# A change to a kernel

A Trainium2 kernel in raw Bass. Each change is traced through the code before it is run; then its result is given, and at the end why.

## The inputs

From the reference program:

~~~python
D_MODEL = 1024
BATCH = 1
SEQ = 512
DEPTH = 1
F32 = jnp.float32
EPS = 1e-6
MEM_LEN = 256
GRID_W = 64
CONV_W = 3
ML_HEADS = 4
ML_HEAD_DIM = 128
ML_WIDTH = ML_HEADS * ML_HEAD_DIM
ML_CHUNK = 64
NA_HEADS = 8
NA_HEAD_DIM = 64
NA_WIDTH = NA_HEADS * NA_HEAD_DIM
NA_WIN_ROWS_MAX = 8
NA_WIN_COLS = 16
XA_HEADS = 4
XA_HEAD_DIM = 128
XA_WIDTH = XA_HEADS * XA_HEAD_DIM
N_BRANCHES = 3
D_FF = 2816
IN_SPLITS = (ML_WIDTH, ML_WIDTH, ML_WIDTH, ML_WIDTH, 4 * ML_HEADS, 3 * NA_WIDTH, XA_WIDTH, N_BRANCHES * D_MODEL)
IN_WIDTH = sum(IN_SPLITS)
NEG_INIT = -1e30
DEPTH_2 = 2
N_A = DEPTH_2 // 2
N_B = DEPTH_2 - N_A
N_HEADS = 16
HEAD_DIM = D_MODEL // N_HEADS
Q_BLOCK = 128
_drawn_inputs = setup_inputs
def setup_inputs(seed=0):
    out = dict(first_inputs(seed))
    for name, value in second_inputs(seed + 1).items():
        if name != "x":
            out[name + "_2"] = value
    return out
def setup_inputs(seed=0):
    import zlib
    import numpy as np
    out = dict(_drawn_inputs(seed))
    spreads = {}
    factors = {'b_ml_igate': 8.0,
     'b_ml_conv': 7.156,
     'ml_norm_g': 2.826,
     'na_rpb': 5.397,
     'mem_norm_g': 8.0,
     'b_merge_gate': 8.0,
     'b_ffn_conv': 4.186,
     'attn_norm_2': 3.394,
     'ffn_norm_2': 5.395,
     'kv_norm_2': 28.728,
     'k_norm_2': 32.707,
     'q_norm_2': 27.253}
    for name, (base, spread) in spreads.items():
        noise = np.random.default_rng([zlib.crc32(name.encode()), seed]).standard_normal(out[name].shape)
        drawn = base * np.exp(spread * noise) if base else spread * noise
        out[name] = __import__('jax').numpy.asarray(drawn.astype(out[name].dtype))
    for name, factor in factors.items():
        out[name] = (out[name] * factor).astype(out[name].dtype)
    return out
~~~

## The kernel

This version passes the check below. Parts that the changes do not touch are left out, as marked.

~~~python
import numpy as np
import concourse.bass as bass
from concourse import mybir
F32 = mybir.dt.float32
F32R = mybir.dt.float32r
ALU = mybir.AluOpType
ACT = mybir.ActivationFunctionType
AX = mybir.AxisListType
P = 128
D = 1024
KB = D // P
S = 512
TB = S // P
M = 256
MB = M // P
# ... lines 16 to 18 left out
UW = KB * P
EPS = 1e-6
NEG = -1e30
ML_H, XA_H, FA_PAIRS, NA_PAIRS = 4, 4, 8, 4
# ... lines 23 to 31 left out
COL, NCOL = {}, 0
for _n, _w in _COLS:
    COL[_n] = NCOL
    NCOL += _w
SLOTS = []
for _n in range(4):
    SLOTS.append((("memk", _n), None))
for _n in range(4):
    SLOTS.append((("memv", _n), None))
for _n in range(4):
    SLOTS.append((("xq", _n), None))
for _j, _un in enumerate((("naq", 0), ("nak", 0), ("nav", 0), ("gate", 0), None, None, None, None)):
    SLOTS.append((_un, ("xa", _j // 4, _j % 4)))
for _p in range(3):
    for _s, _un in enumerate((("naq", _p + 1), ("nak", _p + 1), ("nav", _p + 1), None)):
# ... lines 47 to 57 stand in the diff
BIAS_AFTER = {("naq", 0): 0, ("naq", 1): 1, ("naq", 3): 2, ("mlq", 0): 3}
STEPS = [s for _, s in SLOTS if s is not None and s[0] in ("xa", "na")]
# ... lines 60 to 96 stand in the diff
    def fixed(name, shape, dt=F32):
# ... lines 98 to 103 left out
    X = fixed("X", [P, KB, S])
    XH = fixed("XH", [P, KB, S], F32R)
    XL = fixed("XL", [P, KB, S], F32R)
    RAW = fixed("RAW", [P, NSLOT, UW])
    WH = fixed("WH", [P, NSLOT, UW], F32R)
    WL = fixed("WL", [P, NSLOT, UW], F32R)
    R = fixed("R", [P, S])
    RM = fixed("RM", [P, M])
    SS = fixed("SS", [P, S])
    SQ = fixed("SQ", [P, S])
    TA = fixed("TA", [P, S])
    TC = fixed("TC", [P, S])
    TD = fixed("TD", [P, S])
    TE = fixed("TE", [P, S])
    ONES = fixed("ONES", [P, P])
    BLK = fixed("BLK", [P, P])
    IDN = fixed("IDN", [P, P])
    LO = fixed("LO", [P, P])
    UP = fixed("UP", [P, P])
    PAR = fixed("PAR", [P, NCOL])
    HB = fixed("HB", [P, 24])
    UT = fixed("UT", [P, TB, 64])
    EPSC = fixed("EPSC", [P, 2])
    GE = fixed("GE", [P, KB])
# ... lines 128 to 133 left out
    def at(name, kib, shape, dt=F32):
        n = 4
        for d in shape[1:]:
            n *= d
        assert kib * 1024 + n <= 91 * 1024
        return nc.alloc_sbuf_tensor_at(name, shape, dt, offset=zone + int(kib * 1024))
    NM = at("NM", 90, [P, 2, P])
    Y = at("Y", 0, [P, 12, S])
    MEMT = at("MEMT", 0, [P, KB, M])
    SX = at("SX", 24, [P, 2, S])
    PT = at("PT", 28, [P, 2, S])
    PB = at("PB", 32, [P, 3, S])
    ZERO = at("ZERO", 32, [P, M])
    GU = at("GU", 34, [64, 2, S])
    Q = at("Q", 38, [P, 2, S])
    K = at("K", 42, [P, 2, S])
    V = at("V", 46, [P, 2, TB, P])
    SO = at("SO", 50, [P, 2, S])
    XQ = at("XQ", 38, [P, 4, S])
    MK = at("MK", 46, [P, 4, M])
    MV = at("MV", 50, [P, MB, 4 * P])
    GT = at("GT", 54, [64, 4, S])
    UE = at("UE", 54, [P, ML_H, 4, S])
    MH = at("MH", 62, [P, KB, M], F32R)
    ML = at("ML", 70, [P, KB, M], F32R)
    QN = at("QN", 62, [P, 2, S])
# ... lines 160 to 166 stand in the diff
    GL = at("GL", 72, [P, KB, S], F32R)
# ... lines 168 to 173 left out
    FV = at("FV", 40, [P, 2, TB, P])
    FG = at("FG", 44, [P, 2, S])
    FX = at("FX", 48, [P, 2, S])
    FP = at("FP", 52, [P, 2, S])
    CB = at("CB", 56, [P, 2, 2, S])
    FY = at("FY", 64, [P, KB, S])
# ... lines 180 to 185 stand in the diff
    TRB = bank[4:6]
    OB = bank[6:8]
    NB = bank[7]
    gates_d = nc.dram_tensor("gates_scratch", [2, 64, S], F32, kind="Internal").ap()
    fc_d = nc.dram_tensor("forget_scratch", [16, S], F32, kind="Internal").ap()
    sem = nc.alloc_semaphore
    raw_full = [sem(f"raw_full{s}") for s in range(NSLOT)]
# ... lines 193 to 199 stand in the diff
    epi_done, half_act, v_src, v_ready = sem("epi_done"), sem("half_act"), sem("v_src"), sem("v_ready")
    extra_full = sem("extra_full")
    s_full, s_read, mx_ready, p_exp, p_ready = (sem(n) for n in ("s_full", "s_read", "mx_ready", "p_exp", "p_ready"))
# ... lines 203 to 205 left out
    gate_dve, gate_act, gates_out, ue_in = sem("gate_dve"), sem("gate_act"), sem("gates_out"), sem("ue_in")
    e_arg, e_ready, ms_full, ms_read, mp_ready, mpv_done, nd_free = (
        sem(n) for n in ("e_arg", "e_ready", "ms_full", "ms_read", "mp_ready", "mpv_done", "nd_free"))
    h_ready, h_sq, h_sum, h_rs, y_arg, y_done = (sem(n) for n in ("h_ready", "h_sq", "h_sum", "h_rs", "y_arg", "y_done"))
    yh_ready, y_ready = sem("yh_ready"), sem("y_ready")
    mg_arg, mg_act, mrg, mrg_hi, mrg_lo = (sem(n) for n in ("mg_arg", "mg_act", "mrg", "mrg_hi", "mrg_lo"))
    conv_ready, glu_ready, ff_ready, ffh_ready, ffl_ready = (
        sem(n) for n in ("conv_ready", "glu_ready", "ff_ready", "ffh_ready", "ffl_ready"))
# ... lines 214 to 219 left out
        sem(n) for n in ("fs_full", "fs_read", "fmx", "fp_exp", "fp_ready", "ft_full", "ft_out", "fpv", "fo_free",
                         "fy"))
    oh_ready, ol_ready = sem("oh_ready"), sem("ol_ready")
    out_done = sem("out_done")
    def col(name, n=0, rows=slice(0, P)):
        return PAR[rows, bass.ds(COL[name] + n, 1)]
    def blk(t, n):
        return t[:, bass.ds(n, 1), :].rearrange("p o s -> p (o s)")
# ... lines 228 to 230 left out
    def _(sp):
        def load(u0, j, i, per, src, width):
            s = (u0 + j) % NSLOT
            if u0 + j >= NSLOT:
                sp.wait_ge(lo_ready, i * per + (u0 + j - NSLOT + 1))
            sp.dma_start(RAW[:, s, 0:width], src).then_inc(raw_full[s], 16)
# ... lines 237 to 240 left out
        def stream_down(name, w):
            with sp.Fori(0, 2) as i:
                for j in range(12):
                    k0 = sum(DOWN_KC[:j % 3]) * P
# ... lines 245 to 256 stand in the diff
                    sp.wait_ge(unit_done, 8)
                if p >= 2:
                    sp.wait_ge(s_read, 2 * (SIDX[("na", p - 2, 3)] + 1))
                sp.dma_start(BN[:, p % 2, :, :, :], A["rpb"][p, :, :, :, :]).then_inc(bias_in[p % 2], 16)
            heads = {("mlq", 1): (0,), ("mlq", 2): (1, 2, 3)}.get(UNITS[u], ())
            if heads:
# ... lines 263 to 265 left out
                else:
                    sp.wait_ge(o_free, 2 + 4)
                for h in heads:
# ... lines 269 to 281 stand in the diff
        stream_down("down0", A["w_down0"])
# ... lines 283 to 287 left out
        for p in range(FA_PAIRS + 1):
            for j in range(4):
                if p < FA_PAIRS:
                    load(U["fa"], 4 * p + j, 0, 0, A["w_fa"][4 * p + j, :, :], UW)
                if p >= 1 and j == 0:
                    pp = p - 1
                    if pp == 0:
                        sp.wait_ge(fc_out, 16)
                    if pp >= 2:
                        sp.wait_ge(fs_read, 8 * (pp - 1))
# ... lines 298 to 308 left out
    def _(pool):
        def lo(u0, j, i, per):
            s = (u0 + j) % NSLOT
            pool.wait_ge(hi_ready, i * per + (u0 + j + 1))
            nc.gpsimd.tensor_tensor(WL[:, s, :], RAW[:, s, :], WH[:, s, :].bitcast(F32), ALU.subtract)\
                .then_inc(lo_ready, 1)
        def los(name, iters, per):
            with pool.Fori(0, iters) as i:
                for j in range(per):
                    lo(U[name], j, i, per)
# ... lines 319 to 338 left out
        for u in range(NATT):
            lo(0, u, 0, 0)
            if UNITS[u] in BIAS_AFTER:
# ... lines 342 to 349 left out
                for half in range(2):
                    r = BN[64 * half:64 * half + 64, p % 2, :, :, :].rearrange("p a m j -> p (a m) j")
                    high = r[:, :, 16:64]
                    nc.gpsimd.affine_select(out=high, in_=high, compare_op=ALU.is_ge, fill=NEG, base=7 - 16,
# ... lines 354 to 360 stand in the diff
        los("ain", 6, 4)
# ... lines 362 to 370 left out
    def _(act):
        A_ = nc.scalar.activation
        def hi(u0, j, i, per):
            if not isinstance(i, int) or u0 + j + i * per < NUNITS:
                s = (u0 + j) % NSLOT
                act.wait_ge(raw_full[s], i * (16 * per // NSLOT) + 16 * ((u0 + j) // NSLOT + 1))
                if u0 + j >= NSLOT:
                    act.wait_ge(unit_done, i * per + (u0 + j - NSLOT + 1))
                A_(WH[:, s, :], RAW[:, s, :], ACT.Copy).then_inc(hi_ready, 1)
        AHEAD = 3
        def split(src, n, name, g, dst, width=S):
            c = SPL[name] + n
            if not (isinstance(c, int) and c == 0):
                act.wait_ge(split_ready, c)
            A_(SQ[:, 0:width], src, ACT.Square)
# ... lines 386 to 418 stand in the diff
                for j in range(2):
# ... lines 420 to 428 left out
            if st and st[0] in ("ml", "end") and st[1] >= 1:
                h = st[1] - 1
                if st[2] == 2:
                    act.wait_ge(h_ready, h + 1)
                    A_(SQ[:], FI[:, 0, :], ACT.Square).then_inc(h_sq, 1)
                if st[2] == 3:
                    act.wait_ge(h_sum, h + 1)
# ... lines 436 to 455 stand in the diff
                act.dma_start(gates_d[0, :, :], GU[:, 0, :]).then_inc(gates_out, 16)
                act.dma_start(gates_d[1, :, :], GU[:, 1, :]).then_inc(gates_out, 16)
            if st and st[0] in ("xa", "na"):
                g = SIDX[st]
                nk = M if st[0] == "xa" else S
                for j in range(2):
# ... lines 462 to 464 left out
                    A_(PT[:, j, 0:nk], TRB[j][:, 0:nk], ACT.Copy).then_inc(t_out, 1)
        for n in range(12):
            act.wait_ge(y_ready, n + 1)
# ... lines 468 to 484 stand in the diff
                    if not (at_end and j + AHEAD >= per):
# ... lines 486 to 499 left out
            else:
                with act.Fori(0, iters) as i:
                    body(i, False)
                act.wait_ge(split_ready, SPL[name] + KB)
                if name == "down0":
                    act.wait_ge(fin_sum, 1)
                    A_(TD[:], bank[6][:], ACT.Ln, scale=1.0 / D, bias=EPSC[:, 1:2])
                    act.wait_ge(norm_sum, NORM[name] + 1)
                    act.drain()
# ... lines 509 to 546 left out
        for p in range(FA_PAIRS + 1):
            for s in range(4):
# ... lines 549 to 566 left out
                if p == 0 and s == 0:
                    act.wait_ge(fgate_dve, 1)
                    A_(FC[:, 2, :], FC[:, 2, :], ACT.Abs)
                    act.drain()
# ... lines 571 to 577 stand in the diff
                    act.wait_ge(f_g, p + 1)
                    A_(TE[:], TC[:], ACT.Exp, scale=-1.0).then_inc(f_th, 1)
# ... lines 580 to 597 left out
    @block.vector
    def _(dve):
        v = nc.vector
        def split(src, n, name, g, h, l, width=S, acc=SS):
            dve.wait_ge(sq_ready, SPL[name] + n + 1 if isinstance(n, int) else n + (SPL[name] + 1))
            v.tensor_tensor(acc[:, 0:width], acc[:, 0:width], SQ[:, 0:width], ALU.add)
            v.scalar_tensor_tensor(out=l, in0=src, scalar=g, in1=h.bitcast(F32), op0=ALU.mult,
                                   op1=ALU.subtract).then_inc(split_ready, 1)
        dve.sem_inc(lin_free, 2)
        v.memset(SS[:], 0.0)
        v.memset(TD[:, 0:M], 0.0)
        dve.wait_ge(par_in, 16)
        v.tensor_scalar(HB[:], PAR[:, COL["bmg"]:COL["bmg"] + 24], 0.5, None, ALU.mult)
        ag = PAR[:, COL["ag0"]:COL["ag0"] + KB]
        fin = PAR[:, COL["fin"]:COL["fin"] + KB]
        v.tensor_tensor(ag, ag, fin, ALU.mult)
        v.tensor_tensor(GE[:], fin, fin, ALU.mult)
# ... lines 615 to 626 stand in the diff
                v.tensor_tensor(out_, b[:, 0:in1.shape[1]], in1, ALU.mult).then_inc(lin_free, 1)
# ... lines 628 to 630 left out
        def conv3(c, taps, n, bias, off):
# ... lines 632 to 638 left out
            for k in range(3):
# ... lines 640 to 646 left out
                else:
                    last = v.scalar_tensor_tensor(out=TC[:, 0:S - d], in0=c[:, d:S], scalar=w[k],
# ... lines 649 to 659 stand in the diff
                if m % 4 == 0:
# ... lines 661 to 669 stand in the diff
                nk = M if st[0] == "xa" else S
# ... lines 671 to 717 left out
            if st and st[0] in ("ml", "end") and st[1] >= 1:
# ... lines 719 to 727 stand in the diff
                    v.tensor_tensor(FI[:, 1, :], bank[7][:], FI[:, 1, :], ALU.max)
                    v.tensor_copy(TE[:], bank[4][:])
                    v.tensor_copy(SS[:], bank[6][:]).then_inc(nd_free, 1)
# ... lines 731 to 733 left out
                if s == 2:
                    v.reciprocal(FI[:, 1, :], FI[:, 1, :])
                    dve.drain()
                    v.tensor_tensor(FI[:, 0, :], FI[:, 0, :], TE[:], ALU.mult)
# ... lines 738 to 753 stand in the diff
                trs = [e[0] for e in EXTRA[t]]
                if "tr" in trs:
                    dve.wait_ge(extra_full, extras + trs.index("tr") + 1)
# ... lines 757 to 764 left out
                elif kind in ("memv", "nav", "mlv"):
# ... lines 766 to 772 stand in the diff
                    v.tensor_scalar(GT[:, 0, :], TA[0:64, :], col("gb", 0, slice(0, 64)), None, ALU.add)
                    v.tensor_scalar(TA[64:128, :], TA[64:128, :], col("gb", 0, slice(64, 128)), None, ALU.add)
# ... lines 775 to 797 stand in the diff
                    c = n if kind == "mlq" else 4 + n
                    conv3(TA, ("mlc0", "mlc1", "mlc2"), c, "mlb", -1).then_inc(half_act, 1)
                    halfs += 1
# ... lines 801 to 859 stand in the diff
                v.memset(TC[:], 0.0)
# ... lines 861 to 905 left out
                    v.tensor_tensor(dst[:], LB[(O["ain"] + j) % 2][:], SS[:], ALU.mult).then_inc(lin_free, 1)
# ... lines 907 to 944 left out
        for p in range(FA_PAIRS + 1):
            o0 = O["fa"] + FA_L * p
            for s in range(4):
# ... lines 948 to 968 left out
                if p < FA_PAIRS:
# ... lines 970 to 981 left out
                    dve.wait_ge(unit_done, U["fa"] + 4 * p + s + 1)
                    b = LB[(o0 + (0, 2, 4, 6)[s]) % 2]
# ... lines 984 to 990 stand in the diff
                            v.tensor_tensor_scan(FC[:, 1, :], TE[0:16, :], FC[:, 0, :], 0.0, ALU.mult, ALU.add)\
# ... lines 992 to 1014 left out
    def _(pe):
        mm = nc.tensor.matmul
        def unit(u0, j, i, per, kc, xh, xl, k0, dst, start=True, stop=True, width=S, ready=None, before_last=None):
            s = (u0 + j) % NSLOT
            pe.wait_ge(lo_ready, i * per + (u0 + j + 1))
            for k in range(kc):
                if before_last and k == kc - 1:
                    before_last()
                if ready:
                    pe.wait_ge(ready[0], ready[1] + k + 1)
                w = slice(k * P, (k + 1) * P)
                a, b = xh[:, k0 + k, 0:width], xl[:, k0 + k, 0:width]
                mm(dst[:, 0:width], WH[:, s, w], a, start=start and k == 0, stop=False)
                mm(dst[:, 0:width], WH[:, s, w], b, start=False, stop=False)
                last = mm(dst[:, 0:width], WL[:, s, w], a, start=False, stop=stop and k == kc - 1)
            last.then_inc(unit_done, 1)
        def norm(name, src, width, total):
            pe.wait_ge(split_ready, total)
            if NORM[name]:
                pe.wait_ge(r_ready, NORM[name])
            if name == "down0":
                mm(bank[6][:], ONES[:], TC[:], start=True, stop=True).then_inc(fin_sum, 1)
# ... lines 1037 to 1044 stand in the diff
        def products(st):
# ... lines 1046 to 1081 left out
        for t, (un, st) in enumerate(SLOTS):
# ... lines 1083 to 1110 left out
            if before and before[0] in ("xa", "na"):
# ... lines 1112 to 1131 stand in the diff
                                                   IDN[0:64, 0:64])
# ... lines 1133 to 1138 left out
            if st and st[0] in ("xa", "na"):
                for j in range(2):
                    pe.wait_ge(p_ready, 2 * g + j + 1)
                    if g >= 1:
                        pe.wait_ge(t_out, 2 * g + j - 1)
# ... lines 1144 to 1161 stand in the diff
                    pe.wait_ge(lin_free, i * per + (O[name] + j + 1))
# ... lines 1163 to 1258 left out
def _units(w):
    k, n = w.shape
    return np.ascontiguousarray(w.reshape(k // P, P, n // P, P).transpose(2, 1, 0, 3).reshape(n // P, P, k))
def _cols(v):
    return np.asarray(v).reshape(-1, P).T
def kernel(**inp):
# ... lines 1265 to 1267 left out
    w_in = g["w_in"][0]
    c_ml, c_g, c_na, c_xa, c_mg = 0, 2048, 2064, 3600, 4112
    ml = [_units(w_in[:, c_ml + 512 * k:c_ml + 512 * (k + 1)]) for k in range(4)]
    na = [_units(w_in[:, c_na + 512 * k:c_na + 512 * (k + 1)]) for k in range(3)]
    xq = _units(w_in[:, c_xa:c_xa + 512])
# ... lines 1273 to 1276 left out
    for q, (src, b) in enumerate(((0, bi[0]), (2, bi[1]), (1, bf[0]), (3, bf[1]))):
        wg[:, 32 * q:32 * q + 4] = w_in[:, c_g + 4 * src:c_g + 4 * src + 4]
# ... lines 1279 to 1286 stand in the diff
    def pairs(w, parts):
# ... lines 1288 to 1334 left out
~~~

## The check

Each version is built for the chip and then run in the instruction-level simulator with its race detector on. The run must end, and the outputs must be finite and agree with the reference within bounds. A version can fail by a data race, a semaphore race, a deadlock, NaN or inf, wrong values, a read of memory that it has not written, or a refusal by the build. The simulator fills memory that was never written with NaN and refuses most reads of bytes that still belong to an earlier tile.

## Change 1, to the kernel above

~~~diff
--- before.py
+++ after.py
@@ -47,11 +47,11 @@
         SLOTS.append((_un, ("na", _p, _s)))
 for _s, _un in enumerate(("mlq", "mlk", "mlv", "mlo")):
     SLOTS.append(((_un, 0), ("na", 3, _s)))
-for _h in range(4):
+for _h in range(3):
     for _s, _un in enumerate(("mlq", "mlk", "mlv", "mlo")):
-        SLOTS.append(((_un, _h + 1) if _h < 3 else None, ("ml", _h, _s)))
-for _s in range(4):
-    SLOTS.append((None, ("end", 4, _s)))
+        SLOTS.append(((_un, _h + 1), ("ml", _h, _s)))
+for _q in range(8):
+    SLOTS.append((("mg", _q) if _q < 6 else None, ("ml", 3, _q) if _q < 4 else ("end", 4, _q - 4)))
 UNITS = [u for u, _ in SLOTS if u is not None]
 UIDX = {u: n for n, u in enumerate(UNITS)}
 NATT = len(UNITS)
@@ -60,37 +60,40 @@
 SIDX = {s: n for n, s in enumerate(STEPS)}
 LEV = {}
 VEV = {}
-EXTRA = []
+PRE, EXTRA = [], []
+GATE_T = SLOTS.index((("gate", 0), ("xa", 0, 3)))
 _prev = None
 for _t, (_un, _st) in enumerate(SLOTS):
-    if _un is not None:
-        LEV[_un] = len(LEV)
+    _pre = [("hn", _st[1] - 1)] if _st and _st[0] in ("ml", "end") and _st[1] >= 1 and _st[2] == 3 else []
     _ex = []
-    if _prev is not None and _prev[0] in ("memv", "nav", "mlv", "gate"):
+    if _prev is not None and _prev[0] in ("memv", "nav", "mlv"):
         _ex.append(("tr",) + _prev)
-    if _st is not None and _st[0] in ("ml", "end") and _st[1] >= 1 and _st[2] == 2:
-        _ex.append(("hn", _st[1] - 1))
-    for _e in _ex:
+    if _t == GATE_T + 4:
+        _ex.append(("tr", "gate", 0))
+    for _e in _pre + ([_un] if _un else []) + _ex:
         LEV[_e] = len(LEV)
         if _e[0] == "tr":
             VEV[_e[1:]] = len(VEV)
+    PRE.append(_pre)
     EXTRA.append(_ex)
     _prev = _un
 NL1 = len(LEV)
 U, O = {}, {}
 _u, _o = NATT, NL1
-for _n, _nu, _no in (("merge", 48, 48), ("out", 8, 8), ("up0", 44, 44), ("down0", 24, 8), ("ain", 24, 24),
+for _n, _nu, _no in (("merge", 42, 42), ("out", 8, 8), ("up0", 44, 44), ("down0", 24, 8), ("ain", 24, 24),
                      ("aout", 8, 8), ("up1", 44, 44), ("down1", 24, 8), ("f", 1, 1), ("fa", 32, 0)):
     U[_n], O[_n] = _u, _o
     _u, _o = _u + _nu, _o + _no
+UM, OM = U["merge"] - 6, O["merge"] - 6
 FA_L = 7
 _o = O["fa"] + FA_L * FA_PAIRS
 for _n, _nu, _no in (("bout", 8, 8), ("up2", 44, 44), ("down2", 24, 8)):
     U[_n], O[_n] = _u, _o
     _u, _o = _u + _nu, _o + _no
 NUNITS = _u
-SPL = {"x": 0, "mem": 8, "out": 16, "down0": 24, "aout": 32, "down1": 40, "bout": 48}
-NORM = {"x": 0, "mem": 1, "out": 2, "down0": 3, "aout": 4, "down1": 5, "bout": 6}
+HALF = ("mlq", "mlk", "mlo", "mg")
+SPL = {"mem": 0, "x": 8, "out": 16, "down0": 24, "aout": 32, "down1": 40, "bout": 48}
+NORM = {"mem": 0, "x": 1, "out": 2, "down0": 3, "aout": 4, "down1": 5, "bout": 6}
 def two_blocks(nc, A, out):
     base = (nc.sbuf_base + 63) // 64 * 64
     top = [base]
@@ -160,7 +163,8 @@
     KN = at("KN", 66, [P, 2, S])
     VN = at("VN", 70, [P, 2, TB, P])
     BN = at("BN", 74, [P, 2, 2, 14, GRID])
-    FI = at("FI", 86, [P, 2, S])
+    FI = at("FI", 54, [P, 2, S])
+    EG = at("EG", 76, [P, 6, S])
     YH = at("YH", 24, [P, 12, S], F32R)
     YL = at("YL", 48, [P, 12, S], F32R)
     GH = at("GH", 0, [P, KB, S], F32R)
@@ -180,6 +184,7 @@
     FC = at("FC", 80, [16, 3, S])
     NMR = at("NMR", 86, [P, 2, P], F32R)
     IDR = at("IDR", 87, [P, P], F32R)
+    UE_AT = (0, 3, 2, 1)
     bank = [nc.alloc_psum_tensor(f"bank{b}", [P, S], F32) for b in range(8)]
     LB = bank[0:2]
     SB = bank[2:4]
@@ -193,7 +198,7 @@
     hi_ready, lo_ready, unit_done = sem("hi_ready"), sem("lo_ready"), sem("unit_done")
     lin_free = sem("lin_free")
     par_ready = sem("par_ready")
-    x_in, par_in, mem_in, consts, masks = sem("x_in"), sem("par_in"), sem("mem_in"), sem("consts"), sem("masks")
+    x_in, par_in, mem_in, consts, masks = [sem(f"x_in{h}") for h in range(4)], sem("par_in"), sem("mem_in"), sem("consts"), sem("masks")
     sq_ready, split_ready = sem("sq_ready"), sem("split_ready")
     fin_sum = sem("fin_sum")
     norm_sum, r_ready = sem("norm_sum"), sem("r_ready")
@@ -245,12 +250,12 @@
                     kw = DOWN_KC[j % 3] * P
                     load(U[name], j, i, 12,
                          w[bass.ds(i * 4 + j // 3, 1), :, k0:k0 + kw].rearrange("o p n -> p (o n)"), kw)
-        for h in range(4):
-            sp.dma_start(X[:, 2 * h:2 * h + 2, :], A["x"][:, 2 * h:2 * h + 2, :]).then_inc(x_in, 16)
         sp.dma_start(PAR[:], A["par"]).then_inc(par_in, 16)
         sp.dma_start(MEMT[:], A["mem"]).then_inc(mem_in, 16)
         for u in range(NATT):
             load(0, u, 0, 0, A["w_att"][u, :, :], UW)
+            if u < 4:
+                sp.dma_start(X[:, 2 * u:2 * u + 2, :], A["x"][:, 2 * u:2 * u + 2, :]).then_inc(x_in[u], 16)
             if UNITS[u] in BIAS_AFTER:
                 p = BIAS_AFTER[UNITS[u]]
                 if p == 0:
@@ -269,13 +274,16 @@
                     for g in range(2):
                         for d in range(2):
                             row = gates_d[g, 32 * d + h, :]
-                            sp.dma_start(UE[:, h, 2 * g + d, :], row.partition_broadcast(P)).then_inc(ue_in, 16)
-        with sp.Fori(0, 4) as i:
+                            sp.dma_start(UE[:, UE_AT[h], 2 * g + d, :], row.partition_broadcast(P)).then_inc(ue_in, 16)
+        for j in range(6):
+            c0 = 3 * UW + j % 3 * (UW // 2)
+            load(U["merge"], j, 0, 0, A["w_mrg"][j // 3, :, c0:c0 + UW // 2], UW // 2)
+        with sp.Fori(1, 4) as i:
             for j in range(12):
                 n, r = j // 6, j % 6
                 wd = UW if r < 3 else UW // 2
                 c0 = r * UW if r < 3 else 3 * UW + (r - 3) * wd
-                load(U["merge"], j, i, 12,
+                load(UM, j, i, 12,
                      A["w_mrg"][bass.ds(i * 2 + n, 1), :, c0:c0 + wd].rearrange("o p n -> p (o n)"), wd)
         stream("out", A["w_out"], 2, 4)
         stream("up0", A["w_up0"], 11, 4)
@@ -354,7 +362,11 @@
                                             pattern=[[0, 28], [-1, 48]], channel_multiplier=1)\
                         .then_inc(bias_ready, 1)
                     pool.drain()
-        los("merge", 4, 12)
+        for j in range(6):
+            lo(U["merge"], j, 0, 0)
+        with pool.Fori(1, 4) as i:
+            for j in range(12):
+                lo(UM, j, i, 12)
         los("out", 2, 4)
         los("up0", 11, 4)
         los("down0", 2, 12)
@@ -386,33 +398,37 @@
             A_(dst, src, ACT.Identity, scale=g).then_inc(sq_ready, 1)
         def rstd(name, dst, width, inv):
             act.wait_ge(norm_sum, NORM[name] + 1)
-            A_(SQ[:, 0:width], NB[:, 0:width], ACT.Ln, scale=inv, bias=EPSC[:, 0:1])
+            A_(TE[:, 0:width], NB[:, 0:width], ACT.Ln, scale=inv, bias=EPSC[:, 0:1])
             act.drain()
-            A_(dst, SQ[:, 0:width], ACT.Exp, scale=-0.5).then_inc(r_ready, 1)
+            A_(dst, TE[:, 0:width], ACT.Exp, scale=-0.5).then_inc(r_ready, 1)
         act.wait_ge(par_in, 16)
-        act.wait_ge(x_in, 64)
-        for n in range(KB):
-            split(X[:, n, :], n, "x", col("mix_g", n), XH[:, n, :])
         act.wait_ge(mem_in, 16)
         for n in range(KB):
             split(MEMT[:, n, :], n, "mem", col("mem_g", n), MH[:, n, :], M)
-            if n < 3:
-                hi(0, n, 0, 0)
-        act.wait_ge(consts, 8)
+        def x_split(n):
+            if n % 2 == 0:
+                act.wait_ge(x_in[n // 2], 16)
+            split(X[:, n, :], n, "x", col("mix_g", n), XH[:, n, :])
+        for n in range(AHEAD):
+            hi(0, n, 0, 0)
+        x_split(0)
+        x_split(1)
         act.wait_ge(masks, 1)
-        act.wait_ge(par_ready, 1)
-        A_(GE[:], GE[:], ACT.Ln, bias=EPSC[:, 0:1])
-        act.drain()
-        A_(GE[:], GE[:], ACT.Exp, scale=0.5)
-        act.wait_ge(split_ready, 16)
-        rstd("x", R[:], S, 1.0 / D)
-        act.drain()
         rstd("mem", RM[:], M, 1.0 / D)
-        na_y = 0
         for t, (un, st) in enumerate(SLOTS):
             u = UIDX[un] if un else None
             if un:
                 hi(0, u + AHEAD, 0, 0)
+            if t < 3:
+                x_split(2 * t + 2)
+                x_split(2 * t + 3)
+            if un == ("xq", 0):
+                act.drain()
+                rstd("x", R[:], S, 1.0 / D)
+                act.wait_ge(par_ready, 1)
+                A_(GE[:], GE[:], ACT.Ln, bias=EPSC[:, 0:1])
+                act.drain()
+                A_(GE[:], GE[:], ACT.Exp, scale=0.5)
             if st and st[0] in ("xa", "na"):
                 g = SIDX[st]
                 nk = M if st[0] == "xa" else S
@@ -436,20 +452,25 @@
                     A_(TD[:], TD[:], ACT.Ln, scale=1.0 / P, bias=EPSC[:, 0:1])
                     act.drain()
                     A_(TD[:], TD[:], ACT.Exp, scale=-0.5).then_inc(h_rs, 1)
-            if un and un[0] in ("mlq", "mlk", "mlo"):
-                k = sum(1 for x in UNITS[:u] if x[0] in ("mlq", "mlk", "mlo"))
+            if un and un[0] in HALF:
+                k = sum(1 for x in UNITS[:u] if x[0] in HALF)
                 act.wait_ge(half_act, k + 1)
                 if un[0] == "mlo":
                     A_(SO[:, un[1] % 2, :], TA[:], ACT.Tanh, scale=0.5).then_inc(y_arg, 1)
+                elif un[0] == "mg":
+                    q = un[1]
+                    A_(EG[:, q, :], TA[:], ACT.Tanh, scale=0.5, bias=HB[:, q % 3 * 8 + q // 3:q % 3 * 8 + q // 3 + 1])\
+                        .then_inc(y_arg, 1)
                 else:
                     A_(TA[:], TC[:], ACT.Tanh, scale=0.5).then_inc(y_arg, 1)
-            if un and un[0] == "gate":
+            if t == GATE_T + 1:
                 act.wait_ge(gate_dve, 1)
                 A_(GT[:, 2, :], GT[:, 2, :], ACT.Abs)
                 act.drain()
                 A_(GT[:, 2, :], GT[:, 2, :], ACT.Exp, scale=-1.0)
                 act.drain()
                 A_(GT[:, 2, :], GT[:, 2, :], ACT.Ln, bias=ONES[0:64, 0:1]).then_inc(gate_act, 1)
+            if t == GATE_T + 4:
                 act.wait_ge(gate_dve, 2)
                 A_(GU[:, 1, :], GU[:, 1, :], ACT.Exp, scale=-1.0).then_inc(gate_act, 1)
                 act.wait_ge(gate_act, 2)
@@ -468,17 +489,23 @@
             if n == 0:
                 act.wait_ge(y_done, ML_H)
             A_(YH[:, n, :], Y[:, n, :], ACT.Copy).then_inc(yh_ready, 1)
-        with act.Fori(0, 4) as i:
+        def merged_hi(i, n):
+            act.wait_ge(mrg, i * 2 + (n + 1))
+            A_(blk(GH, i * 2 + n), TA[:], ACT.Copy).then_inc(mrg_hi, 1)
+        for n in range(2):
+            for b in range(3):
+                hi(U["merge"], 3 * n + b + AHEAD, 0, 0)
+            merged_hi(0, n)
+        with act.Fori(1, 4) as i:
             for n in range(2):
                 for b in range(3):
-                    hi(U["merge"], 6 * n + b + AHEAD, i, 12)
-                    act.wait_ge(mg_arg, i * 6 + (3 * n + b + 1))
+                    hi(UM, 6 * n + b + AHEAD, i, 12)
+                    act.wait_ge(mg_arg, i * 6 + (3 * n + b - 5))
                     A_(TC[:] if b == 0 else TD[:] if b == 1 else TE[:], TA[:], ACT.Tanh, scale=0.5,
                        bias=HB[:, bass.ds(i * 2 + (b * 8 + n), 1)]).then_inc(mg_act, 1)
                 for b in range(3):
-                    hi(U["merge"], 6 * n + 3 + b + AHEAD, i, 12)
-                act.wait_ge(mrg, i * 2 + (n + 1))
-                A_(blk(GH, i * 2 + n), TA[:], ACT.Copy).then_inc(mrg_hi, 1)
+                    hi(UM, 6 * n + 3 + b + AHEAD, i, 12)
+                merged_hi(i, n)
         def residual(name, iters, per, outs, gain, last=False, between=None):
             def body(i, at_end):
                 for j in range(per):
@@ -571,7 +598,7 @@
                     A_(FC[:, 2, :], FC[:, 2, :], ACT.Exp, scale=-1.0)
                     act.drain()
                     A_(FC[:, 2, :], FC[:, 2, :], ACT.Ln, bias=ONES[0:16, 0:1]).then_inc(fgate_act, 1)
-                if p == 0 and s == 1:
+                if p == 0 and s == 2:
                     act.wait_ge(fgate_dve, 2)
                     act.dma_start(fc_d[:, :], FC[:, 1, :]).then_inc(fc_out, 16)
                 if p < FA_PAIRS and s == 3:
@@ -615,12 +642,13 @@
         v.tensor_scalar(PAR[:, COL["qn"]:COL["qn"] + 1], PAR[:, COL["qn"]:COL["qn"] + 1], 0.125, None, ALU.mult)
         dve.drain().then_inc(par_ready, 1)
         for n in range(KB):
+            split(MEMT[:, n, :], n, "mem", col("mem_g", n), MH[:, n, :], ML[:, n, :], M, TD)
+            dve.drain()
+        def x_split(n):
             split(X[:, n, :], n, "x", col("mix_g", n), XH[:, n, :], XL[:, n, :])
             dve.drain()
-        for n in range(KB):
-            split(MEMT[:, n, :], n, "mem", col("mem_g", n), MH[:, n, :], ML[:, n, :], M, TD)
-            dve.drain()
-        dve.wait_ge(r_ready, 2)
+        x_split(0)
+        x_split(1)
         def read_lin(ev, out_, in1, scalar=None):
             b = LB[LEV[ev] % 2]
             if scalar is None:
@@ -649,11 +677,14 @@
                                                   in1=TC[:, 0:S - d], op0=ALU.mult, op1=ALU.add)
             return last
         halfs = 0
-        vsrc = 0
         extras = 0
-        pairs = 0
         MC = 0.25 * 128 ** -0.5
         for t, (un, st) in enumerate(SLOTS):
+            if t < 3:
+                x_split(2 * t + 2)
+                x_split(2 * t + 3)
+            if un in (("memk", 0), ("xq", 0)):
+                dve.wait_ge(r_ready, 1 if un[0] == "memk" else 2)
             if st and st[0] == "ml":
                 h, s = st[1], st[2]
                 m = 4 * h + s
@@ -661,9 +692,9 @@
                     dve.wait_ge(ue_in, 64 * (h + 1))
                 if m == 0:
                     dve.wait_ge(t_full, 2 * len(STEPS))
-                v.tensor_scalar(SX[:, 0, P * s:S], UE[:, h, 0, P * s:S], UT[:, s, h:h + 1], 0.0,
+                v.tensor_scalar(SX[:, 0, P * s:S], UE[:, UE_AT[h], 0, P * s:S], UT[:, s, h:h + 1], 0.0,
                                 ALU.subtract, ALU.max)
-                v.tensor_scalar(SX[:, 1, 0:P * (s + 1)], UE[:, h, 1, 0:P * (s + 1)], UT[:, s, 32 + h:33 + h], 0.0,
+                v.tensor_scalar(SX[:, 1, 0:P * (s + 1)], UE[:, UE_AT[h], 1, 0:P * (s + 1)], UT[:, s, 32 + h:33 + h], 0.0,
                                 ALU.subtract, ALU.max).then_inc(e_arg, 1)
             if st and st[0] in ("xa", "na"):
                 g = SIDX[st]
@@ -719,9 +750,9 @@
                 h, s = st[1] - 1, st[2]
                 if s == 0:
                     dve.wait_ge(mpv_done, 4 * h + 4)
-                    v.scalar_tensor_tensor(out=FI[:, 0, :], in0=bank[5][:], scalar=-1.0, in1=UE[:, h, 2, :],
+                    v.scalar_tensor_tensor(out=FI[:, 0, :], in0=bank[5][:], scalar=-1.0, in1=UE[:, UE_AT[h], 2, :],
                                            op0=ALU.mult, op1=ALU.max)
-                    v.scalar_tensor_tensor(out=FI[:, 1, :], in0=bank[7][:], scalar=-1.0, in1=UE[:, h, 3, :],
+                    v.scalar_tensor_tensor(out=FI[:, 1, :], in0=bank[7][:], scalar=-1.0, in1=UE[:, UE_AT[h], 3, :],
                                            op0=ALU.mult, op1=ALU.max)
                     dve.drain()
                     v.tensor_tensor(FI[:, 0, :], bank[5][:], FI[:, 0, :], ALU.max)
@@ -738,16 +769,11 @@
                     v.tensor_tensor(FI[:, 1, :], FI[:, 1, :], SS[:], ALU.mult)
                     dve.drain()
                     v.tensor_tensor(FI[:, 0, :], FI[:, 0, :], FI[:, 1, :], ALU.add).then_inc(h_ready, 1)
-                if s == 3:
-                    dve.wait_ge(h_rs, h + 1)
-                    v.scalar_tensor_tensor(out=FI[:, 0, :], in0=FI[:, 0, :], scalar=col("mlg", h), in1=TD[:],
-                                           op0=ALU.mult, op1=ALU.mult)
-                    dve.drain()
-                    v.scalar_tensor_tensor(out=FI[:, 0, :], in0=SO[:, h % 2, :], scalar=1.0, in1=FI[:, 0, :],
-                                           op0=ALU.add, op1=ALU.mult)
-                    dve.drain()
-                    v.tensor_scalar(Y[:, 4 + h, :], FI[:, 0, :], 0.5, None, ALU.mult).then_inc(y_done, 1)
-                    dve.drain()
+            for e in PRE[t]:
+                extras += 1
+                dve.wait_ge(extra_full, extras)
+                v.tensor_copy(TD[:], LB[LEV[e] % 2][:]).then_inc(lin_free, 1)
+                dve.drain().then_inc(h_sum, 1)
             if un:
                 kind, n = un
                 dve.wait_ge(unit_done, UIDX[un] + 1)
@@ -766,7 +792,6 @@
                     w = M if kind == "memv" else S
                     read_lin(un, TC[:, 0:w], RM[:] if kind == "memv" else R[:])
                     dve.drain().then_inc(v_src, 1)
-                    vsrc += 1
                 elif kind == "gate":
                     read_lin(un, TA[:], R[:])
                     dve.drain()
@@ -775,23 +800,6 @@
                     dve.drain()
                     v.tensor_scalar(GT[:, 1, :], TA[64:128, :], 0.0, None, ALU.min)
                     v.tensor_copy(GT[:, 2, :], TA[64:128, :]).then_inc(gate_dve, 1)
-                    dve.wait_ge(gate_act, 1)
-                    v.tensor_tensor(GT[:, 1, :], GT[:, 1, :], GT[:, 2, :], ALU.subtract)
-                    v.memset(TE[0:64, :], 1.0)
-                    dve.drain()
-                    v.tensor_tensor_scan(GT[0:32, 2, :], TE[0:32, :], GT[0:32, 1, :], 0.0, ALU.mult, ALU.add)
-                    v.tensor_tensor_scan(GT[32:64, 2, ::-1], TE[32:64, :], GT[32:64, 1, ::-1], 0.0, ALU.mult,
-                                         ALU.add)
-                    dve.drain()
-                    v.tensor_tensor(GT[:, 3, :], GT[:, 0, :], GT[:, 2, :], ALU.subtract)
-                    dve.drain()
-                    v.tensor_tensor_scan(GU[0:32, 0, :], GT[0:32, 3, :], GT[0:32, 3, :], NEG, ALU.max, ALU.max)
-                    v.tensor_tensor_scan(GU[32:64, 0, ::-1], GT[32:64, 3, ::-1], GT[32:64, 3, ::-1], NEG, ALU.max,
-                                         ALU.max)
-                    dve.drain()
-                    v.tensor_tensor(GU[:, 1, :], GT[:, 2, :], GU[:, 0, :], ALU.add).then_inc(gate_dve, 1)
-                    vsrc += 1
-                    dve.drain().then_inc(v_src, 1)
                 elif kind in ("mlq", "mlk"):
                     read_lin(un, TA[:], R[:])
                     dve.drain()
@@ -801,59 +809,86 @@
                     dve.wait_ge(y_arg, halfs)
                     v.scalar_tensor_tensor(out=(Q if kind == "mlq" else K)[:, n % 2, :], in0=TA[:], scalar=1.0,
                                            in1=TC[:], op0=ALU.add, op1=ALU.mult)
-                elif kind == "mlo":
+                elif kind in ("mlo", "mg"):
                     read_lin(un, TA[:], R[:])
                     dve.drain().then_inc(half_act, 1)
                     halfs += 1
                     dve.wait_ge(y_arg, halfs)
                 dve.drain().then_inc(epi_done, 1)
+            if t == GATE_T + 2:
+                dve.wait_ge(gate_act, 1)
+                v.tensor_tensor(GT[:, 1, :], GT[:, 1, :], GT[:, 2, :], ALU.subtract)
+                v.memset(TE[0:64, :], 1.0)
+                dve.drain()
+                v.tensor_tensor_scan(GT[0:32, 2, :], TE[0:32, :], GT[0:32, 1, :], 0.0, ALU.mult, ALU.add)
+                v.tensor_tensor_scan(GT[32:64, 2, ::-1], TE[32:64, :], GT[32:64, 1, ::-1], 0.0, ALU.mult,
+                                     ALU.add)
+            if t == GATE_T + 3:
+                v.tensor_tensor(GT[:, 3, :], GT[:, 0, :], GT[:, 2, :], ALU.subtract)
+                dve.drain()
+                v.tensor_tensor_scan(GU[0:32, 0, :], GT[0:32, 3, :], GT[0:32, 3, :], NEG, ALU.max, ALU.max)
+                v.tensor_tensor_scan(GU[32:64, 0, ::-1], GT[32:64, 3, ::-1], GT[32:64, 3, ::-1], NEG, ALU.max,
+                                     ALU.max)
+                dve.drain()
+                v.tensor_tensor(GU[:, 1, :], GT[:, 2, :], GU[:, 0, :], ALU.add).then_inc(gate_dve, 1)
+                dve.drain().then_inc(v_src, 1)
             for e in EXTRA[t]:
                 extras += 1
                 dve.wait_ge(extra_full, extras)
                 b = LB[LEV[e] % 2]
-                if e[0] == "hn":
-                    v.tensor_copy(TD[:], b[:]).then_inc(lin_free, 1)
-                    dve.drain().then_inc(h_sum, 1)
+                kind, n = e[1:]
+                if kind == "memv":
+                    d, w = MV[:, :, n * P:(n + 1) * P], M
+                elif kind == "nav":
+                    d, w = VN[:, n % 2, :, :], S
+                elif kind == "mlv":
+                    d, w = V[:, n % 2, :, :], S
                 else:
-                    kind, n = e[1:]
-                    if kind == "memv":
-                        d, w = MV[:, :, n * P:(n + 1) * P], M
-                    elif kind == "nav":
-                        d, w = VN[:, n % 2, :, :], S
-                    elif kind == "mlv":
-                        d, w = V[:, n % 2, :, :], S
-                    else:
-                        d, w = UT[:], 4 * 64
-                    v.tensor_copy(d, b[:, 0:w].rearrange("p (t c) -> p t c", c=d.shape[2])).then_inc(lin_free, 1)
-                    dve.drain().then_inc(v_ready, 1)
+                    d, w = UT[:], 4 * 64
+                v.tensor_copy(d, b[:, 0:w].rearrange("p (t c) -> p t c", c=d.shape[2])).then_inc(lin_free, 1)
+                dve.drain().then_inc(v_ready, 1)
+            if PRE[t]:
+                h = PRE[t][0][1]
+                dve.wait_ge(h_rs, h + 1)
+                v.scalar_tensor_tensor(out=FI[:, 0, :], in0=FI[:, 0, :], scalar=col("mlg", h), in1=TD[:],
+                                       op0=ALU.mult, op1=ALU.mult)
+                dve.drain()
+                v.scalar_tensor_tensor(out=FI[:, 0, :], in0=SO[:, h % 2, :], scalar=1.0, in1=FI[:, 0, :],
+                                       op0=ALU.add, op1=ALU.mult)
+                dve.drain()
+                v.tensor_scalar(Y[:, 4 + h, :], FI[:, 0, :], 0.5, None, ALU.mult).then_inc(y_done, 1)
+                dve.drain()
         dve.sem_inc(y_ready, 12 - 2)
         for n in range(12):
             dve.wait_ge(yh_ready, n + 1)
             v.tensor_tensor(YL[:, n, :], Y[:, n, :], YH[:, n, :].bitcast(F32), ALU.subtract).then_inc(mrg_lo, 1)
-        with dve.Fori(0, 4) as i:
+        def merge_block(i, n, gates, u0, o0, j0):
+            for b in range(3):
+                g = gates[b]
+                dve.wait_ge(unit_done, i * 12 + (u0 + j0 + b + 1))
+                v.scalar_tensor_tensor(out=g, in0=g, scalar=1.0, in1=LB[(o0 + j0 + b) % 2][:],
+                                       op0=ALU.add, op1=ALU.mult).then_inc(lin_free, 1)
+                dve.drain()
+                if b == 1:
+                    v.tensor_tensor(gates[0], gates[0], gates[1], ALU.add)
+            v.tensor_tensor(gates[0], gates[0], gates[2], ALU.add)
+            dve.drain()
+            v.tensor_scalar(TA[:], gates[0], 0.5, None, ALU.mult).then_inc(mrg, 1)
+            dve.wait_ge(mrg_hi, i * 2 + (n + 1))
+            v.tensor_tensor(blk(GL, i * 2 + n), TA[:], blk(GH, i * 2 + n).bitcast(F32), ALU.subtract)\
+                .then_inc(mrg_lo, 1)
+            dve.drain()
+        for n in range(2):
+            merge_block(0, n, [EG[:, 3 * n + b, :] for b in range(3)], U["merge"], O["merge"], 3 * n)
+        with dve.Fori(1, 4) as i:
             for n in range(2):
                 for b in range(3):
                     j = 6 * n + b
-                    dve.wait_ge(unit_done, i * 12 + (U["merge"] + j + 1))
-                    v.tensor_tensor(TA[:], LB[(O["merge"] + j) % 2][:], R[:], ALU.mult).then_inc(lin_free, 1)
+                    dve.wait_ge(unit_done, i * 12 + (UM + j + 1))
+                    v.tensor_tensor(TA[:], LB[(OM + j) % 2][:], R[:], ALU.mult).then_inc(lin_free, 1)
                     dve.drain().then_inc(mg_arg, 1)
-                    dve.wait_ge(mg_act, i * 6 + (3 * n + b + 1))
-                for b in range(3):
-                    j = 6 * n + 3 + b
-                    g = (TC, TD, TE)[b]
-                    dve.wait_ge(unit_done, i * 12 + (U["merge"] + j + 1))
-                    v.scalar_tensor_tensor(out=g[:], in0=g[:], scalar=1.0, in1=LB[(O["merge"] + j) % 2][:],
-                                           op0=ALU.add, op1=ALU.mult).then_inc(lin_free, 1)
-                    dve.drain()
-                    if b == 1:
-                        v.tensor_tensor(TC[:], TC[:], TD[:], ALU.add)
-                v.tensor_tensor(TC[:], TC[:], TE[:], ALU.add)
-                dve.drain()
-                v.tensor_scalar(TA[:], TC[:], 0.5, None, ALU.mult).then_inc(mrg, 1)
-                dve.wait_ge(mrg_hi, i * 2 + (n + 1))
-                v.tensor_tensor(blk(GL, i * 2 + n), TA[:], blk(GH, i * 2 + n).bitcast(F32), ALU.subtract)\
-                    .then_inc(mrg_lo, 1)
-                dve.drain()
+                    dve.wait_ge(mg_act, i * 6 + (3 * n + b - 5))
+                merge_block(i, n, (TC[:], TD[:], TE[:]), UM, OM, 6 * n + 3)
         def residual(name, iters, per, outs, gain, last=False, between=None):
             v.memset(SS[:], 0.0)
             if name == "down0":
@@ -984,7 +1019,7 @@
                     if s < 2:
                         v.tensor_tensor(TA[:], b[:], R[:], ALU.mult).then_inc(lin_free, 1)
                         dve.drain().then_inc(q_raw, 1)
-                        if p == 0 and s == 0:
+                        if p == 0 and s == 1:
                             dve.wait_ge(fgate_act, 1)
                             v.tensor_tensor(FC[:, 0, :], FC[:, 2, :], FC[:, 0, :], ALU.subtract)
                             dve.drain()
@@ -1037,8 +1072,6 @@
             mm(NB[:, 0:width], ONES[:], src, start=True, stop=True).then_inc(norm_sum, 1)
         pe.wait_ge(consts, 8)
         pe.wait_ge(masks, 1)
-        norm("x", SS[:], S, 16)
-        norm("mem", TD[:, 0:M], M, 16)
         def need(un):
             pe.wait_ge(epi_done, UIDX[un] + 1)
         extras = 0
@@ -1112,20 +1145,27 @@
                 products(before)
             if before and before[0] == "ml":
                 ml_products(before[1], before[2])
+            for e in PRE[t]:
+                pe.wait_ge(lin_free, LEV[e] + 1)
+                pe.wait_ge(h_sq, e[1] + 1)
+                mm(LB[LEV[e] % 2][:], ONES[:], SQ[:], start=True, stop=True).then_inc(extra_full, 1)
             if un:
                 o = LEV[un]
                 pe.wait_ge(lin_free, o + 1)
                 if un[0] in ("memk", "memv"):
-                    unit(0, UIDX[un], 0, 0, KB, MH, ML, 0, LB[o % 2], width=M)
+                    unit(0, UIDX[un], 0, 0, KB, MH, ML, 0, LB[o % 2], width=M,
+                         ready=(split_ready, SPL["mem"]) if t == 0 else None)
                 else:
-                    unit(0, UIDX[un], 0, 0, KB, XH, XL, 0, LB[o % 2])
+                    unit(0, UIDX[un], 0, 0, KB, XH, XL, 0, LB[o % 2],
+                         ready=(split_ready, SPL["x"]) if un == ("xq", 0) else None)
+                if t == 0:
+                    norm("mem", TD[:, 0:M], M, SPL["mem"] + KB)
+                if un == ("xq", 0):
+                    norm("x", SS[:], S, SPL["x"] + KB)
             for e in EXTRA[t]:
                 o = LEV[e]
                 pe.wait_ge(lin_free, o + 1)
-                if e[0] == "hn":
-                    pe.wait_ge(h_sq, e[1] + 1)
-                    last = mm(LB[o % 2][:], ONES[:], SQ[:], start=True, stop=True)
-                elif e[1] == "gate":
+                if e[1] == "gate":
                     pe.wait_ge(v_src, VEV[e[1:]] + 1)
                     for k in range(TB):
                         last = nc.tensor.transpose(LB[o % 2][:, 64 * k:64 * k + 64], GT[:, 3, P * k:P * (k + 1)],
@@ -1144,18 +1184,19 @@
                     for k in range(MB if kind == "xa" else TB):
                         last = nc.tensor.transpose(TRB[j][:, P * k:P * (k + 1)], SX[:, j, P * k:P * (k + 1)], IDN[:])
                     last.then_inc(t_full, 1)
-        with pe.Fori(0, 4) as i:
+        def branch(u0, o0, j, i, b):
+            pe.wait_ge(lin_free, i * 12 + (o0 + j + 1))
+            unit(u0, j, i, 12, 4, YH, YL, (4, 0, 8)[b], LB[(o0 + j) % 2])
+        pe.wait_ge(mrg_lo, 12)
+        for j in range(6):
+            branch(U["merge"], O["merge"], j, 0, j % 3)
+        with pe.Fori(1, 4) as i:
             for j in range(12):
-                n, r = j // 6, j % 6
-                pe.wait_ge(lin_free, i * 12 + (O["merge"] + j + 1))
-                dst = LB[(O["merge"] + j) % 2]
-                if r < 3:
-                    unit(U["merge"], j, i, 12, KB, XH, XL, 0, dst)
+                if j % 6 < 3:
+                    pe.wait_ge(lin_free, i * 12 + (OM + j + 1))
+                    unit(UM, j, i, 12, KB, XH, XL, 0, LB[(OM + j) % 2])
                 else:
-                    b = (1, 0, 2)[r - 3]
-                    if j == 3:
-                        pe.wait_ge(mrg_lo, 12)
-                    unit(U["merge"], j, i, 12, 4, YH, YL, 4 * b, dst)
+                    branch(UM, OM, j, i, j % 6 - 3)
         def linear(name, iters, per, xh, xl, ready, norm_of=None, before_last=None):
             def body(i, first):
                 for j in range(per):
@@ -1279,8 +1320,9 @@
         gb[32 * q:32 * q + 4] = b
     of = {"memk": kv[0:4], "memv": kv[4:8], "xq": xq, "naq": na[0], "nak": na[1], "nav": na[2],
           "gate": _units(wg), "mlq": ml[0], "mlk": ml[1], "mlv": ml[2], "mlo": ml[3]}
+    mg = _units(w_in[:, c_mg:])
+    of["mg"] = [mg[q % 3 * 8 + q // 3] for q in range(6)]
     w_att = np.stack([of[k][n] for k, n in UNITS])
-    mg = _units(w_in[:, c_mg:])
     br = [_units(g[k][0]) for k in ("w_br_ml", "w_br_na", "w_br_xa")]
     w_mrg = np.stack([np.concatenate([mg[n], mg[8 + n], mg[16 + n], br[0][n], br[1][n], br[2][n]], axis=1)
                       for n in range(KB)])
~~~

### Trace

1. The diff in order.
- SLOTS: the ml loop covers heads 0 to 2. Eight closing slots carry `("mg", 0..5)` beside `("ml", 3, 0..3)` and `("end", 4, 0..3)`.
- PRE is split from EXTRA. `hn` moves from s=2 to PRE at s=3, and the gate transpose moves to `GATE_T + 4`.
- merge shrinks to 42 units, with UM and OM as shifted bases. SPL and NORM swap mem and x.
- FI moves to 54 KiB, EG is new at 76, and `UE_AT` permutes the heads of UE.
- `x_in` becomes four semaphores. SP interleaves X with the weights, and the merge loads are peeled. Pool does the same.
- ACT: rstd uses TE, x splits move into slots 0 to 2, mg tanh goes into EG, the gate work is spread, and merge is peeled.
- ACT and DVE: the forget gate steps move by one slot.
- DVE: the same moves, the tail of the head output goes behind `un` and EXTRA, and `merge_block` is added.
- PE: norms follow the first memk and xq units, PRE matmuls are added, and `branch` is added. Host: the mg weights join `of`.

2. Unit and bank counts. Attention units were 4+4+4+12+1+16 = 41 and become 47. Extras are 4+4+4+1 transposes and 4 `hn`, 17, so NL1 goes from 58 to 64. Then 64+42 = 106 equals 58+48. UM = 41 and OM = 58; at i=1, j=0 the unit is 12+41 = 53 = 47+6, straight after the six peeled. OM differs from O by 6 and i*12 is even, so `LB[(OM + j) % 2]` keeps parity. ACT looks ahead 47 to 49 from the slots, 50 to 55 peeled, and 56 onward at i=1 with j=3. At i=3 it ends at j=14, unit 91, the third of out. Every unit is covered once.

3. Does the start deadlock? SPL mem is 0, so ACT and DVE alternate through 8 mem splits. ACT issues hi for 0, 1, 2, splits x 0 and 1, then waits norm_sum 1. PE's first memk unit needs lo_ready 1 and split_ready 8, and norm("mem") follows. DVE has finished mem and x 0 and 1 by then. At t=0 ACT adds x 2 and 3, and DVE consumes them before waiting r_ready 1. At xq 0, PE waits split_ready 16, then r_ready 1, then increments norm_sum to 2. No cycle.

4. `act.wait_ge(consts, 8)` is removed. Can EPSC be read too early? Its first reader is rstd("mem"), behind norm_sum 1, which PE increments only after its own `pe.wait_ge(consts, 8)`. That wait carries the order. rstd now writes TE, whose first DVE write in the slots is at t=17, after r_ready 2.

5. Gate chain, GATE_T = 15. gate_dve 1 at t=15, ACT's gate_act 1 at t=16, scans at t=17, GU with gate_dve 2 and v_src at t=18, transpose and DMA at t=19. VEV of gate is 5 (four memv, then nav 0), so PE waits v_src 6, reached at t=18. No printed drain follows the scans of t=17 before the t=18 read of `GT[:, 2, :]`; the xa step between them is left out, as are the waits that guard PB against the gate DMA. Neither can be decided from printed lines.

6. UE, FI and EG in KiB. UE slots are 54-62, 62-70, 70-78, 78-86; heads 0, 1, 2, 3 take slots 0, 3, 2, 1. FI is 54-58, planes 0 and 1 of head 0. Its first write is at ml(1,0), when those planes have been used by SX on the same engine, and the inputs are planes 2 and 3 at 58-62. `EG[:, 0]` at 76-78 is plane 3 of head 2, read by DVE at ml(3,0) before the mg epilogue increments half_act. EG 1 to 5 cover 78-88, head 1 and old BN. GL blocks 0 and 1 occupy 72-76, below EG, and block 2 comes after EG is consumed. No overlap bites.

7. Merge values. q = 3n+b gives HB column b*8+n and weight mg[b*8+n]. `(4, 0, 8)[b]` equals the old 4*(1,0,2). mg_arg at i=1 starts from 1 in both engines. mrg, mrg_hi and mrg_lo keep their counts. PE waits mrg_lo 12 before the first branch. Agreement throughout.

8. Is SO still the right head when the tail reads it? SO is `[P, 2, S]`. ACT writes `A_(SO[:, un[1] % 2, :], TA[:], ACT.Tanh, scale=0.5).then_inc(y_arg, 1)`. The slot `("ml", 1, 3)` carries `("mlo", 2)`, so this writes `SO[:, 0, :]`. In the same slot PRE is `("hn", 0)`.

9. DVE order in that slot after the change: PRE copies TD and increments h_sum. Then `kind in ("mlo", "mg")` writes TA, increments half_act and executes `dve.wait_ge(y_arg, halfs)`. That returns only after ACT has written head 2's gate into `SO[:, 0, :]`. EXTRA transposes mlv. Only then does `if PRE[t]` run with h = 0 and read `in0=SO[:, h % 2, :]`, the same `SO[:, 0, :]`. Head 0's gate from `("mlo", 0)`, written at na(3,3), is gone.

10. The removed block stood under `if s == 3`, ahead of `if un:`. Its SO read therefore preceded the half_act increment that lets ACT overwrite the slot; two buffers sufficed.

11. The other heads. At ml(2,3), `("mlo", 3)` writes `SO[:, 1, :]` and then h = 1 reads it, again the wrong gate. At ml(3,3) the unit is mg 3, which writes EG, so h = 2 reads mlo 2 correctly. At end(4,3) h = 3 is correct. Heads 0 and 1 are multiplied by 1+tanh of heads 2 and 3.

12. Race or value error? DVE's read follows y_arg, so overwrite and read are ordered. The next write to `SO[:, 0, :]` does not exist, since mlo ends at 3. The bytes are written, finite and in bounds. Waits still complete: ACT serves h_sum, then half_act, in the order DVE produces them.

13. Forget gate: DVE waits fgate_act 1 at s=1, ACT sends at s=2 after fgate_dve 2, and SP's fc_out wait is at p=1. It closes on the printed waits.

14. Weighing: the hidden items of step 5 are only possible. The SO overwrite happens on every schedule and puts two of four mLSTM heads under foreign output gates in Y rows 4 and 5, which flow into the merge. The forecast is a run that ends with finite but wrong outputs.

Verdict before the run: it gives wrong values (chance of passing: 4 in 100).

### Result

The version deadlocked.

~~~text
DeadlockException: Deadlock detected!
simulate(): machine quiescent with 7 timeline(s) still parked — deadlock:
  Core 0: ACT waits for SP, SP waits for ACT.
  The program has branches, so an instruction said to be still to come may never run.
  Core 0: ACT is stuck at I-3476 (EventSemaphore, just before kernel.py:391): raw_full3 (Sem103) is 1072 and must be >= 1088. SP I-845 (DMACopy, kernel.py:241) would add 16, but comes 2 instructions after I-842, where SP is stuck; 11 more instructions would add to it.
  Core 0: SP is stuck at I-842 (DMACopy, kernel.py:307): fc_out (Sem173) is 0 and must be >= 16. ACT I-3483 (DMACopy, kernel.py:603) would add 16, but comes 7 instructions after I-3476, where ACT is stuck.
  Core 0: PL is stuck at I-1658 (TensorTensor, kernel.py:321): hi_ready (Sem104) is 271 and must be >= 272. ACT I-3477 (Activation, kernel.py:391) would add 1, but comes 1 instruction after I-3476, where ACT is stuck; 58 more instructions would add to it.
  Core 0: DVE is stuck at I-6605 (TensorScalarPtr, kernel.py:1007): q_rs (Sem179) is 1 and must be >= 2. ACT I-3481 (Activation, kernel.py:590) would add 1, but comes 6 instructions after I-3476, where ACT is stuck; 14 more instructions would add to it.
  Core 0: PE is stuck at I-12520 (EventSemaphore, just before kernel.py:1274): lin_free (Sem107) is 256 and must be >= 257. DVE I-6606 (EventSemaphore, just before kernel.py:1031) would add 1, but comes 1 instruction after I-6605, where DVE is stuck; 64 more instructions would add to it.
~~~

## Trying a fix

ACT is parked on `raw_full3`, 1072 against 1088, and SP on `fc_out`, 0 against 16. `U["fa"]` is 266, and `hi_ready` 271 puts ACT at unit 271, fa unit 5. At p=0, s=2 its lookahead of 3 asks for that unit before `act.dma_start(fc_d[:, :], FC[:, 1, :])`. SP loads fa unit 4 at p=1, j=0, then waits for that DMA before loading unit 5. Moving the send from s=1 to s=2 set it off; step 13 missed the lookahead. SP must load unit 5 first; testing `j == 1` does this and keeps the moved gate work. The `SO` overwrite of steps 8 to 11 is hidden behind the deadlock. Its factor must be read before the `mlo` epilogue, so that multiply moves into the PRE loop.

~~~diff
--- before.py
+++ after.py
@@ -298,5 +298,5 @@
                 if p < FA_PAIRS:
                     load(U["fa"], 4 * p + j, 0, 0, A["w_fa"][4 * p + j, :, :], UW)
-                if p >= 1 and j == 0:
+                if p >= 1 and j == 1:
                     pp = p - 1
                     if pp == 0:
@@ -775,4 +775,7 @@
                 v.tensor_copy(TD[:], LB[LEV[e] % 2][:]).then_inc(lin_free, 1)
                 dve.drain().then_inc(h_sum, 1)
+                v.scalar_tensor_tensor(out=FI[:, 0, :], in0=SO[:, e[1] % 2, :], scalar=1.0, in1=FI[:, 0, :],
+                                       op0=ALU.add, op1=ALU.mult)
+                dve.drain()
             if un:
                 kind, n = un
@@ -853,7 +856,4 @@
                 v.scalar_tensor_tensor(out=FI[:, 0, :], in0=FI[:, 0, :], scalar=col("mlg", h), in1=TD[:],
                                        op0=ALU.mult, op1=ALU.mult)
-                dve.drain()
-                v.scalar_tensor_tensor(out=FI[:, 0, :], in0=SO[:, h % 2, :], scalar=1.0, in1=FI[:, 0, :],
-                                       op0=ALU.add, op1=ALU.mult)
                 dve.drain()
                 v.tensor_scalar(Y[:, 4 + h, :], FI[:, 0, :], 0.5, None, ALU.mult).then_inc(y_done, 1)
~~~

Unit 5 now loads before SP waits for `fc_out`, and ACT sends at s=2 before it asks for unit 6. The later pairs keep their `fs_read` counts. The gate factor is applied after `extra_full`, hence after ACT has squared `FI`, and before `half_act` lets ACT replace `SO`. Semaphore counts and space stay the same. The left-out SP loads and the rest of the fa pipeline are the remaining risk, which seems modest. Chance of passing: 83 in 100.

The patched version passed the check.

The run confirms that the deadlock is gone and that the outputs agree with the reference; the patched version was not run on a chip. It cures the deadlock, and on the printed code the `SO` hunks put the read of head h's gate back before the write of head h+2's. No run tested the `SO` hunks alone, so the runs do not prove that they were needed. With the SP edit, the transfers under that test are issued one weight load later for each pair but the last, which has no weight load beside it. Sending `fc_d` at `s == 1` again is another place to mend, untried.

## Why change 1 failed

Each queue executes its waits in order, so a load that stands behind a wait cannot serve what must come before that wait's increment. This comes from the code: SP issues its loads and its `fc_out` wait in one stream. Before the change the send stood at `s == 1`, where ACT had needed only fa unit 4, loaded ahead of the wait. On a chip this would hang too: the Trainium skill's page on debugging hangs names unsatisfiable semaphore waits as a cause.

For `SO` the rule is that two buffers serve only while head h is read before head h+2 is written. The removed `s == 3` block kept that order by standing before `if un:`.

The trace in hindsight. Step 13 went wrong: "It closes on the printed waits." It placed SP's wait at p=1 after ACT's send at p=0, s=2, but ACT consumes three units ahead, so the two positions meet. The printed `load(U["fa"], 4 * p + j, ...)` before the `j == 0` test, set against `AHEAD = 3`, gives unit 4 loaded and unit 5 needed. That comparison would have raised the cycle. The call of `hi` in ACT's fa loop is among the left-out lines, so the lookahead there had to be inferred from the other loops; the message confirms it, with ACT stuck at unit 271 ahead of the send.

Steps 8 to 12 hold on the printed code. Their slots come before the deadlock, but the run stopped before any output was compared, so the message neither confirms nor refutes the wrong gates of steps 8 to 11. The patched version mends that fault along with the deadlock, so its pass does not show what the overwrite alone would have done. Step 14 ranked the overwrite first without settling whether the run ends, and its forecast of a run that ends was false.

To carry over. When a change delays a DMA whose completion the load queue waits for, compare the last unit loaded before that wait with the furthest unit the issuing engine must consume, lookahead included, before it issues the DMA.
